# A change to a kernel

A Trainium2 kernel in raw Bass. Each change is traced through the code before it is run; then its result is given, and at the end why.

## The inputs

From the reference program:

~~~python
D_MODEL = 1024
BATCH = 1
SEQ = 512
DEPTH = 2
D_MIX = D_MODEL
N_DIRS = 2
DN_HEADS = 4
DN_DK = 128
DN_DV = 128
DN_KEY = DN_HEADS * DN_DK
DN_VAL = DN_HEADS * DN_DV
DN_CONV = 5
DN_CHUNK = 64
HY_WIDTH = D_MIX - DN_VAL
HY_ORDER = 2
HY_SHORT = 3
HY_EMB = 33
HY_FILTER_HIDDEN = 64
HY_DIRS = 2
HY_FAST_DECAY_PCT = 0.3
HY_SLOW_DECAY_PCT = 1.5
HY_DECAY_TARGET = 1e-2
D_FF = 2816
RMS_EPS = 1e-6
_O_Q = DN_KEY
_O_K = 2 * DN_KEY
_O_V = _O_K + DN_VAL
_O_Z = _O_V + DN_VAL
_O_B = _O_Z + N_DIRS * DN_HEADS
_O_A = _O_B + N_DIRS * DN_HEADS
D_IN = _O_A + 3 * HY_WIDTH
IN_SPLITS = (_O_Q, _O_K, _O_V, _O_Z, _O_B, _O_A)
N_MIXERS = 2
N_ATTN_LAYERS = (DEPTH + 1) // 2
N_POOL_LAYERS = DEPTH // 2
GRID_W = 64
EPS = 1e-6
HEAD_DIM = 64
N_HEADS = D_MODEL // HEAD_DIM
N_KV_HEADS = 4
GQA_GROUP = N_HEADS // N_KV_HEADS
Q_BLOCK = 128
ROPE_THETA = 10000.0
ROPE_PAIRS = HEAD_DIM // 4
QKV_DIM = (N_HEADS + 2 * N_KV_HEADS) * HEAD_DIM
POOL_WINDOWS = (2, 4, 8, 16)
MEM_LEN = 256
def setup_inputs(seed=0):
    out = dict(first_inputs(seed))
    for name, value in second_inputs(seed + 1).items():
        if name != "x":
            out[name + "_2"] = value
    return out
def setup_inputs(seed=0):
    import zlib
    import numpy as np
    out = dict(_drawn_inputs(seed))
    spreads = {}
    factors = {'ffn1_norm': 2.858,
     'dn_norm': 4.247,
     'hy_f_freq': 7.313,
     'hy_norm': 2.939,
     'ffn2_norm': 4.752,
     'attn_norm_2': 5.619,
     'attn_q_gain_2': 8.0,
     'attn_k_gain_2': 8.0,
     'xattn_norm_2': 7.494,
     'mem_norm_2': 5.213,
     'ffn_conv_b_2': 8.218,
     'pool_norm_2': 2.741,
     'pool_scale_2': 2.694,
     'ffn_norm_2': 3.156}
    for name, (base, spread) in spreads.items():
        noise = np.random.default_rng([zlib.crc32(name.encode()), seed]).standard_normal(out[name].shape)
        drawn = base * np.exp(spread * noise) if base else spread * noise
        out[name] = __import__('jax').numpy.asarray(drawn.astype(out[name].dtype))
    for name, factor in factors.items():
        out[name] = (out[name] * factor).astype(out[name].dtype)
    return out
~~~

## The kernel

This version passes the check below. Parts that the changes do not touch are left out, as marked.

~~~python
import math
from contextlib import ExitStack, contextmanager
import numpy as np
import concourse.bass as bass
from concourse import mybir
F32 = mybir.dt.float32
F32R = mybir.dt.float32r
ACT = mybir.ActivationFunctionType
ALU = mybir.AluOpType
AXIS = mybir.AxisListType
P = 128
T = 512
# ... lines 13 to 15 left out
TT = T // P
D_FF = 2816
NF = D_FF // P
HEADS = 4
DIRS = 2
# ... lines 21 to 53 left out
        self.block = nc.Block()
# ... lines 55 to 58 left out
    def sem(self, what):
        if what not in self.made:
            self.made[what] = self.ctx.enter_context(self.nc.semaphore(f"{self.name}_{what}"))
        return self.made[what]
    def sb(self, name, shape, dtype=F32):
        return self.ctx.enter_context(self.nc.sbuf_tensor(f"{self.name}_{name}", shape, dtype))
# ... lines 65 to 78 left out
    def sem(self, what):
        return self.stage.sem(self.prefix + what)
class Steps:
    def __init__(self, eng, sem):
        self.eng, self.sem, self.count, self.base = eng, sem, 0, 0
    def then_wait(self, ins):
        ins.then_inc(self.sem, 1)
        self.count += 1
        self.eng.wait_ge(self.sem, self.base + self.count)
    @contextmanager
    def loop(self, i, turns, per_turn):
        before, self.base, self.count = self.base + self.count, self.base + self.count + i * per_turn, 0
        yield
        assert self.count == per_turn, self.count
        self.base, self.count = before + turns * per_turn, 0
def over_heads(ap, n):
    return ap.unsqueeze(2).broadcast_to([P, ap.shape[1], n])
def for_heads(ap, heads=HEADS):
    return ap.unsqueeze(1).broadcast_to([P, heads, ap.shape[1]])
# ... lines 98 to 103 left out
    def __init__(self, nc, ctx, m, name, src, first, slots=(0, 1)):
        self.nc, self.m, self.src, self.first, self.slots = nc, m, src, first, slots
        self.loaded = [ctx.enter_context(nc.semaphore(f"{name}_early{slot}")) for slot in range(2)]
    def load(self, sp, S, turns=None):
# ... lines 108 to 111 left out
    def split_act(self, act, S, used=None):
# ... lines 113 to 125 left out
    def loads(self, sp, S, src, first, turns, base, width=UNIT):
# ... lines 127 to 137 left out
    def split_act(self, act, nc, S, slot, turn, width=UNIT):
# ... lines 139 to 141 left out
    def split_dve(self, dve, nc, S, slot, turn, width=UNIT):
# ... lines 143 to 149 left out
    square_dve(nc, m, steps, KD - 1, S.sem("squares"))
def square_dve(nc, m, steps, d, done=None):
    steps.then_wait(nc.vector.tensor_tensor(m.sq[:, :], m.x[:, d, :], m.x[:, d, :], ALU.mult))
    last = nc.vector.tensor_tensor(m.ssq[:, :], m.ssq[:, :], m.sq[:, :], ALU.add)
# ... lines 154 to 158 left out
    pe.wait_ge(S.sem("squares"), 1)
# ... lines 160 to 168 left out
def refine_rsqrt(nc, steps, y, root, square, tmp, eps=EPS):
    steps.then_wait(nc.vector.reciprocal(y, root))
    steps.then_wait(nc.vector.tensor_tensor(tmp, y, y, ALU.mult))
    steps.then_wait(nc.vector.scalar_tensor_tensor(tmp, square, eps, tmp, op0=ALU.add, op1=ALU.mult))
# ... lines 173 to 181 left out
def residual_dve(dve, nc, m, S, steps, d, psum, scale, gain, free=None):
    xd = m.x[:, d, :]
    nc.vector.scalar_tensor_tensor(xd, psum, scale, xd, op0=ALU.mult, op1=ALU.add).then_inc(S.sem("x_new"), 1)
# ... lines 185 to 191 left out
def pair_pe(pe, nc, m, S, ring, i, base, x_tiles, first=False, free="pair_free"):
# ... lines 193 to 205 left out
def free_banks(dve, S, free="pair_free"):
# ... lines 207 to 213 left out
        def _(sp):
            ring.loads(sp, S, w, first + 2, turns - 1, 1)
            then.load(sp, S, turns)
        @S.block.tensor
        def _(pe):
            for i in range(turns):
                pair_pe(pe, nc, m, S, ring, i, 0, lambda k: (m.o_hi[:, k, :], m.o_lo[:, k, :]))
# ... lines 221 to 248 left out
def ffn(nc, m, early, name, w_pair, pair_first, w_down, down_first, scale, gain, then, conv_column=None):
# ... lines 250 to 260 left out
        def _(sp):
            ring.loads(sp, S, w_pair, pair_first + 2, turns - 1, 1)
            ring.loads(sp, S, w_down, down_first, KD, turns, half_width)
            if then is not None:
                then.load(sp, S, turns + KD)
# ... lines 266 to 414 left out
        self.nc, self.name, self.at, self.end = nc, name, m.o_at, m.o_at + 2 * KD * T * 4
# ... lines 416 to 425 left out
        last = nc.tensor.matmul(m.bank[7][:, t:t + 1], ssq[:, t * P:(t + 1) * P], m.inv_d[:, 0:1],
                                start=True, stop=True)
# ... lines 428 to 434 left out
def rows_pe(pe, nc, m, S, ring, turn, banks, x_tile, tiles, waits=None, first=None):
# ... lines 436 to 453 left out
    scale = float(A_DIM) ** -0.5
    with ExitStack() as ctx:
        def sb(name, shape, dtype=F32):
            return ctx.enter_context(nc.sbuf_tensor("a_" + name, shape, dtype))
# ... lines 458 to 460 left out
        q_t = sb("q_t", [P, 8, T])
        k_t = sb("k_t", [P, A_KV, T])
# ... lines 463 to 475 left out
            def _(sp):
                sp.dma_start(rope[:, :, :, :], io["c_rope"]).then_inc(S.sem("tables"), 16)
                sp.dma_start(gain_qk[:, :, :, :], io["a_gain"]).then_inc(S.sem("tables"), 16)
                ring.loads(sp, S, io["w_qkv"], 2, 2, 1)
# ... lines 480 to 482 left out
                    pe.wait_ge(S.sem("squares"), 1)
# ... lines 484 to 497 left out
                        pe.wait_ge(S.sem("moved"), n - 3)
# ... lines 499 to 539 left out
                        .then_inc(S.sem("moved"), 1)
# ... lines 541 to 604 left out
            def _(sp):
                out_early.load(sp, S)
# ... lines 607 to 612 left out
            part = S.sb("part", [P, 4])
# ... lines 614 to 703 left out
def cross_attention(nc, m, io, i, early, gain, out_early, then):
    scale = float(X_DIM) ** -0.5
    mem_gain = column2(m, i, C2_MEM)
    H_T = lambda k: (m.h_hi[:, k, :], m.h_lo[:, k, :])
    with ExitStack() as ctx:
        def sb(name, shape, dtype=F32):
            return ctx.enter_context(nc.sbuf_tensor(f"x{i}_{name}", shape, dtype))
        o_region(nc, ctx, m, f"x{i}")
        q_t = sb("q_t", [P, KD, T])
        k_t = sb("k_t", [P, KD, MEM])
# ... lines 714 to 725 left out
            def _(sp):
                sp.dma_start(mem[:, :, :], io["mem_t"]).then_inc(S.sem("mem_loaded"), 16)
                ring.loads(sp, S, w, first + 2, 5, 1)
# ... lines 729 to 849 left out
            def _(sp):
                out_early.load(sp, S)
# ... lines 852 to 856 left out
            part = S.sb("part", [P, 4])
# ... lines 858 to 887 left out
                        last.then_inc(S.sem("o_done"), 1)
# ... lines 889 to 900 left out
                        act.wait_ge(S.sem("o_done"), 2 * h)
# ... lines 902 to 905 left out
                        act.wait_ge(S.sem("o_done"), 2 * h + c + 1)
# ... lines 907 to 943 left out
        def _(sp):
            sp.dma_start(share[:, :, :], io["c_share"]).then_inc(S.sem("share"), 16)
            then.load(sp, S)
# ... lines 947 to 961 left out
        def _(act):
            root_act(act, nc, m, S)
            for d in range(KD):
                act.wait_ge(S.sem("mapped"), min(KD, 2 * (d // 2) + 2))
                hidden_act(act, nc, m, S, d, gain)
                if d == KD // 2:
                    then.split_act(act, S, (S.sem("mapped"), KD))
# ... lines 969 to 997 left out
def mixer_in(nc, m, early, io, L, qkv_t, z_t, hy_t, gates):
    first = L * 14
    col = lambda at: m.cols[:, L * N_COLS + at:L * N_COLS + at + 1]
    with Stage(nc, f"mixin{L}") as S:
# ... lines 1002 to 1012 left out
        def _(sp):
            sp.dma_start(ba[:, :], io["w_ba"][L]).then_inc(S.sem("ba_loaded"), 16)
            ring.loads(sp, S, io["w_in"], first + 2, 6, 1)
            sp.dma_start(m.masks[:, :, :, :], io["c_masks"]).then_inc(S.sem("masks"), 16)
            sp.wait_ge(S.sem("masks"), 16)
# ... lines 1018 to 1071 left out
        def _(dve):
# ... lines 1073 to 1085 left out
            def taps(n):
                src = raw[:, n % 2, :]
# ... lines 1088 to 1099 left out
            for n in range(28):
                turn, slot, j = n // 4, n // 2 % 2, n % 2
                dve.wait_ge(S.sem(f"w_used{slot}" if j else f"tile_done{slot}"), turn + 1)
                dst = z_t[:, n - 12, :] if 12 <= n < 16 else raw[:, n % 2, :]
# ... lines 1104 to 1118 left out
def unit_length(nc, m, S, qkv_t):
    N = 2 * HEADS
    squares = m.normed
# ... lines 1122 to 1181 left out
            .then_inc(S.sem("to_end"), 1)
# ... lines 1183 to 1202 left out
        v.act.wait_ge(S.sem("to_end"), 1)
# ... lines 1204 to 1219 left out
def filters(nc, m, io, L, dft, spec, qkv_t, gates):
    with Stage(nc, f"filter{L}") as S:
# ... lines 1222 to 1233 left out
        unit, values = unit_length(nc, m, S, qkv_t), gate_values(nc, m, S, gates, L)
        both = nc.alloc_sbuf_tensor_at(f"filter{L}_both", [P, 2, TT, ORDERS * HY], F32, offset=m.o_at)
# ... lines 1236 to 1247 left out
        def _(pe):
# ... lines 1249 to 1263 left out
            for t in range(TT):
                for o in range(ORDERS):
# ... lines 1266 to 1268 left out
                    for d in range(DIRS):
                        src = (hid, late)[d]
# ... lines 1271 to 1276 left out
            for n in range(2 * ORDERS * 2):
                f, o, part = n // 4, n // 2 % 2, n % 2
# ... lines 1279 to 1308 left out
        def _(dve):
# ... lines 1310 to 1344 left out
            for t in range(TT):
                dve.wait_ge(S.sem(f"fade_loaded{t % 2}"), 16 * (t // 2 + 1))
                for o in range(ORDERS):
# ... lines 1348 to 1357 left out
                    nc.vector.tensor_tensor(both[:, 1, t, o * HY:(o + 1) * HY], tmp[:, 0, :], tmp[:, 1, :],
                                            ALU.subtract).then_inc(S.sem("combined"), 1)
                    dve.wait_ge(S.sem("combined"), n + 1)
            values.dve_last()
            for n in range(2 * ORDERS * 2):
                f, o, part = n // 4, n // 2 % 2, n % 2
# ... lines 1364 to 1369 left out
                nc.vector.tensor_tensor(at_mirror, a, b, ALU.subtract).then_inc(S.sem("spectrum_out"), 1)
def hyena(nc, m, L, hy_t, dft, spec):
    with Stage(nc, f"hyena{L}") as S:
        half = T // 2
        fold = S.sb("fold", [P, 2, 2, HY])
        gates = S.sb("gates", [P, ORDERS, TT, HY])
# ... lines 1376 to 1385 left out
        def _(pool):
            nc.gpsimd.tensor_copy(gates_back[:, :, :], hy_t[:, HYT:3 * HYT, half:T][:, :, ::-1])\
                .then_inc(S.sem("turned_back"), 1)
        @S.block.tensor
        def _(pe):
            for n in range(12):
# ... lines 1392 to 1397 left out
                for c in range(HYT):
                    if n < 4:
                        src = folded_t[:, n // 2, c, n % 2 * P:(n % 2 + 1) * P]
                    elif n % TT < 2:
                        src = hy_t[:, n // TT * HYT + c, n % TT * P:(n % TT + 1) * P]
                    else:
                        src = gates_back[:, (n // TT - 1) * HYT + c, (n % TT - 2) * P:(n % TT - 1) * P]
                    last = nc.tensor.transpose(m.bank[n % 4][:, c * P:(c + 1) * P], src, m.ident[:, :])
                last.then_inc(S.sem("rows_turned"), 1)
            for o in range(ORDERS):
# ... lines 1408 to 1421 left out
                for t in range(2):
                    if o:
                        pe.wait_ge(S.sem("unfolded"), t + 1)
                    for part in (1, 0):
# ... lines 1426 to 1432 left out
                        last.then_inc(S.sem(f"convolved{part}"), 1)
# ... lines 1434 to 1440 left out
        def _(act):
            for n in range(12):
                act.wait_ge(S.sem("rows_turned"), n + 1)
                dst = fold[:, n // 2, n % 2, :] if n < 4 else gates[:, n // TT - 1, n % TT, :]
                nc.scalar.activation(dst, m.bank[n % 4][:, :], ACT.Copy).then_inc(S.sem("rows_out"), 1)
# ... lines 1446 to 1459 left out
            for c in range(HYT):
                act.wait_ge(S.sem("weighted"), c + 1)
                nc.scalar.activation(m.o_hi[:, HYT + c, :], tmp[:, c, :], ACT.Copy).then_inc(S.sem("o_hi"), 1)
        @S.block.vector
        def _(dve):
# ... lines 1465 to 1468 left out
            for o in range(ORDERS):
# ... lines 1470 to 1485 left out
                for t in range(2):
# ... lines 1487 to 1493 left out
                    for i in range(2):
                        dst = tmp[:, 2 + i, :] if o == 0 else z[:, t + 2 * i, :]
# ... lines 1496 to 1509 left out
            for c in range(HYT + 1):
# ... lines 1511 to 1516 left out
                if c:
                    dve.wait_ge(S.sem("o_hi"), c)
                    nc.vector.tensor_tensor(m.o_lo[:, HYT + c - 1, :], tmp[:, c - 1, :],
                                            m.o_hi[:, HYT + c - 1, :].bitcast(F32), ALU.subtract)
def delta_rule(nc, m, L, z_t, qkv_t, gates, then):
    out = [nc.alloc_sbuf_tensor_at(f"delta{L}_out{l}", [P, HEADS, T], F32, offset=m.o_at + l * KD * T * 4)
           for l in range(DIRS)]
    with Stage(nc, f"delta{L}") as S:
        def lane_buffers(l):
# ... lines 1526 to 1759 stand in the diff
        gated = S.sb("gated", [P, HEADS, T])
        diag = S.sb("diag", [P, HEADS, TT, P])
        @S.block.sync
        def _(sp):
            then.load(sp, S)
        @S.block.tensor
        def _(pe):
            for h in range(HEADS):
# ... lines 1768 to 1773 left out
            for h in range(HEADS):
                pe.wait_ge(S.sem("diag"), h + 1)
                nc.tensor.matmul(m.bank[h][:, :], m.ones[:, :], diag[:, h, :, :], start=True, stop=True)\
                    .then_inc(S.sem("spread"), 1)
        @S.block.scalar
        def _(act):
# ... lines 1780 to 1785 left out
            for h in range(HEADS):
                act.wait_ge(S.sem("weighed"), h + 1)
                nc.scalar.activation(m.o_hi[:, h, :], gated[:, h, :], ACT.Copy).then_inc(S.sem("o_hi"), 1)
            then.split_act(act, S)
        @S.block.vector
        def _(dve):
# ... lines 1792 to 1805 left out
            dve.wait_ge(S.sem("gated"), HEADS)
            for h in range(HEADS + 1):
                if h < HEADS:
                    dve.wait_ge(S.sem("spread"), h + 1)
# ... lines 1810 to 1817 left out
SBUF_TOP = 224 * 1024 - 64
def persistent(nc, ctx):
    m = Group()
    def sb(name, shape, dtype=F32):
        return ctx.enter_context(nc.sbuf_tensor(name, shape, dtype))
# ... lines 1823 to 1840 left out
    m.ident = sb("ident", [P, P])
    m.ones = sb("ones", [P, P])
# ... lines 1843 to 1845 left out
    at = SBUF_TOP
    def top(name, shape, dtype=F32):
# ... lines 1848 to 1851 left out
        at = (at - size) // GRID * GRID
# ... lines 1853 to 1859 left out
    m.bank = [ctx.enter_context(nc.psum_tensor(f"bank{b}", [P, T], F32)) for b in range(8)]
# ... lines 1861 to 1863 left out
def column2(m, i, first):
    at = DEPTH * N_COLS + i * N_COLS2 + first
    return lambda k: m.cols[:, at + k:at + k + 1]
def begin(nc, m, io, gain, then):
    with Stage(nc, "begin") as S:
        @S.block.sync
        def _(sp):
            sp.dma_start(m.cols[:, :], io["cols"]).then_inc(S.sem("cols"), 16)
            for k in range(0, KD, 2):
                sp.dma_start(m.x[:, k:k + 2, :], io["x_t"][:, k:k + 2, :]).then_inc(S.sem(f"x_loaded{k // 2}"), 16)
            then.load(sp, S)
            sp.dma_start(m.ident[:, :], io["c_ident"]).then_inc(S.sem("consts"), 16)
            sp.dma_start(m.final[:, :], io["c_final"]).then_inc(S.sem("consts"), 16)
            sp.wait_ge(S.sem("consts"), 32)
        @S.block.gpsimd
        def _(pool):
            nc.gpsimd.memset(m.ones[:, :], 1.0)
            nc.gpsimd.memset(m.mean[:, :], 1.0 / D)
            nc.gpsimd.memset(m.inv_d[:, 0:1], 1.0 / D)
            nc.gpsimd.memset(m.inv_d[:, 1:2], 1.0 / P)
            nc.gpsimd.memset(m.inv_d[:, 2:3], 1.0)
            nc.gpsimd.memset(m.inv_d[:, 3:4], 0.0)
            nc.gpsimd.memset(m.eps[:, :], EPS)
        @S.block.scalar
        def _(act):
            act.wait_ge(S.sem("cols"), 16)
            for k in range(KD):
                if k % 2 == 0:
                    act.wait_ge(S.sem(f"x_loaded{k // 2}"), 16)
                nc.scalar.activation(m.h_hi[:, k, :], m.x[:, k, :], ACT.Copy, scale=gain(k)).then_inc(S.sem("next_h_hi"), 1)
            then.split_act(act, S)
# ... lines 1895 to 1906 left out
def final_norm(nc, m, io, name, which, gain=None, then=None, out=None):
# ... lines 1908 to 1910 left out
            def _(sp):
                then.load(sp, S)
        @S.block.tensor
        def _(pe):
            mean_square_pe(pe, nc, m, S)
        @S.block.scalar
        def _(act):
            root_act(act, nc, m, S)
            if out is None:
                for d in range(KD):
                    hidden_act(act, nc, m, S, d, gain)
                then.split_act(act, S)
# ... lines 1923 to 1940 left out
            def _(sp):
                for k in range(KD):
                    sp.wait_ge(S.sem("x_new"), k + 1)
                    sp.dma_start(out[:, k, :], m.x[:, k, :]).then_inc(S.sem("stored"), 16)
                sp.wait_ge(S.sem("stored"), 16 * KD)
def mixer(nc, m, io, L, early, gain, out_early, then):
    with ExitStack() as ctx:
        def sb(name, shape):
            return ctx.enter_context(nc.sbuf_tensor(f"mix{L}_" + name, shape, F32))
        o_region(nc, ctx, m, f"mix{L}")
        gates = Group()
        gates.raw, gates.tmp, gates.ea = sb("raw", [P, TT, 16]), sb("tmp", [P, 4, TT, 8]), sb("ea", [P, 8])
        gates.g, gates.beta = sb("g", [P, TT, 8]), sb("beta", [P, TT, 8])
# ... lines 1954 to 1960 stand in the diff
            def sb2(name, shape):
                return inner.enter_context(nc.sbuf_tensor(f"mix{L}_" + name, shape, F32))
            hy_t = sb2("hy_t", [P, 12, T])
            assert nc.sbuf_base <= m.arena_end, nc.sbuf_base
            mixer_in(nc, m, early, io, L, qkv_t, z_t, hy_t, gates)
            table = sb2("dft", [P, DFT_COLS])
            def view(at, n, w):
                return table[:, at:at + n * w].rearrange("p (a b) -> p a b", a=n)
# ... lines 1969 to 2023 left out
    return np.concatenate([_tiles(g), _tiles(u)], axis=2)
# ... lines 2025 to 2027 left out
def _rows(w):
    n = w.shape[1]
    return w.reshape(2, 4, P, n // T, T).transpose(3, 0, 2, 1, 4).reshape(-1, P, UNIT)
def _features(x):
    t, d = x.shape
# ... lines 2033 to 2038 stand in the diff
    r = np.arange(P)
# ... lines 2040 to 2047 stand in the diff
    def cos_sin(units, per_pi):
        angle = np.pi * (units % (2 * per_pi)) / per_pi
        return np.cos(angle), np.sin(angle)
    def tiled(a):
        return a.reshape(-1, P, a.shape[1]).transpose(1, 0, 2).reshape(P, -1)
# ... lines 2053 to 2055 left out
    c["c_dft"] = np.concatenate([tiled(a) for a in (lag_cos, lag_sin, plus, minus, plus.T / (2 * T), minus.T / (2 * T))],
                                1).astype(f32)
# ... lines 2058 to 2077 left out
    both = range(DEPTH)
# ... lines 2079 to 2132 left out
~~~

## The check

Each version is built for the chip and then run in the instruction-level simulator with its race detector on. The run must end, and the outputs must be finite and agree with the reference within bounds. A version can fail by a data race, a semaphore race, a deadlock, NaN or inf, wrong values, a read of memory that it has not written, or a refusal by the build. The simulator fills memory that was never written with NaN and refuses most reads of bytes that still belong to an earlier tile.

## Change 1, to the kernel above

~~~diff
--- before.py
+++ after.py
@@ -1526,234 +1526,321 @@
             b = Group()
             def sb(name):
                 return S.sb(f"{name}{l}", [P, HEADS, P])
-            b.into = S.sb(f"into{l}", [P, 3 * HEADS, P])
-            b.q_t, b.k_t = b.into[:, 0:HEADS, :], b.into[:, HEADS:2 * HEADS, :]
-            b.a, b.u = sb("a"), sb("u")
-            b.k_beta, b.k_end, b.v = sb("k_beta"), sb("k_end"), sb("v")
-            b.x2, b.x2_t = sb("x2"), sb("x2_t")
-            b.gaps = b.w_t = sb("gaps_w_t")
-            b.down = b.x4 = sb("down_x4")
-            b.across = b.x4_t = sb("across_x4_t")
-            b.grow = b.x8_t = sb("grow_x8_t")
-            b.near, b.far = sb("near"), sb("far")
-            b.attn, b.q_decayed = sb("attn"), sb("q_decayed")
+            b.gaps = b.a = b.far = sb("gaps_far")
+            b.down, b.across, b.near = sb("down"), sb("across"), sb("near")
+            b.attn = [sb("attn_even"), sb("attn_odd")]
+            b.grow = b.q_decayed = [sb("q_decayed_even"), sb("q_decayed_odd")]
+            b.k_end = [sb("k_end_even"), sb("k_end_odd")]
+            b.v = [sb("v_even"), sb("v_odd")]
             b.x, b.y = sb("x"), sb("y")
+            b.x2, b.x2_t, b.x4, b.x4_t = sb("x2"), sb("x2_t"), sb("x4"), sb("x4_t")
+            b.x8_t = b.v_new = sb("x8_t")
             b.p = [sb("p_even"), sb("p_odd")]
-            b.v_new, b.state = sb("v_new"), sb("state")
-            b.bank = [m.bank[3 * l + i] for i in range(3)] + [m.bank[6 + l]]
+            b.state = sb("state")
+            b.bank = [m.bank[3 * l + i] for i in range(3)]
+            b.ahead = m.bank[6 + l]
             return b
         lanes = [lane_buffers(l) for l in range(DIRS)]
         def heads(bank):
             return bank[:, :].rearrange("p (h n) -> p h n", h=HEADS)
         def chunk(l, n):
-            return n if l == 0 else 3 - n
+            return n if l == 0 else TT - 1 - n
+        def part(which, l, n):
+            c = chunk(l, n)
+            return qkv_t[:, which * HEADS:(which + 1) * HEADS, c * P:(c + 1) * P]
         def sem(what, l):
             return S.sem(f"{what}{l}")
-        @S.block.gpsimd
-        def _(pool):
-            with pool.Fori(0, TT) as n:
-                for l, b in enumerate(lanes):
-                    nc.gpsimd.tensor_copy(b.into[:, :, :], qkv_t[:, :, bass.ds(chunk(l, n) * P, P)])\
-                        .then_inc(sem("chunk_in", l), 1)
-                for l, b in enumerate(lanes):
-                    pool.wait_ge(sem("attn_raw", l), n + 1)
-                    nc.gpsimd.tensor_tensor(b.attn[:, :, :], b.attn[:, :, :], for_heads(m.masks[:, l, 0, :]), ALU.mult)\
-                        .then_inc(sem("attn", l), 1)
-                    pool.wait_ge(sem("exponentials", l), n + 1)
-                    nc.gpsimd.tensor_tensor(b.q_decayed[:, :, :], b.q_t[:, :, :], b.grow[:, :, :], ALU.mult)\
-                        .then_inc(sem("q_decayed", l), 1)
-                for l, b in enumerate(lanes):
-                    pool.wait_ge(sem("kk_qk", l), n + 1)
-                    pool.wait_ge(sem("v_rows", l), n + 1)
-                    pool.wait_ge(sem("q_decayed", l), n + 1)
         @S.block.tensor
         def _(pe):
+            def wait(what, l, n):
+                pe.wait_ge(sem(what, l), n + 1)
             def product(bank, lhs_t, rhs, stop_sem=None):
                 for h in range(HEADS):
                     last = nc.tensor.matmul(bank[:, h * P:(h + 1) * P], lhs_t[:, h, :], rhs[:, h, :],
                                             start=True, stop=True)
                 if stop_sem is not None:
                     last.then_inc(stop_sem, 1)
-            def turn(bank, src, stop_sem=None, at=0):
+            def turn(bank, src, stop_sem):
                 for h in range(HEADS):
-                    last = nc.tensor.transpose(bank[:, h * P:(h + 1) * P], src[:, at + h, :], m.ident[:, :])
-                if stop_sem is not None:
-                    last.then_inc(stop_sem, 1)
-            with pe.Fori(0, TT) as n:
-                def wait(what, l):
-                    pe.wait_ge(sem(what, l), n + 1)
-                for l, b in enumerate(lanes):
-                    wait("chunk_in", l)
-                    product(b.bank[0], b.k_t, b.k_t)
-                    product(b.bank[1], b.k_t, b.q_t, sem("kk_qk", l))
-                    wait("mask_g", l)
-                    pe.wait_ge(sem("o_out", l), n)
-                    nc.tensor.matmul(b.bank[3][:, :], m.ones[:, :], b.gaps[:, :, :], start=True, stop=True)\
+                    last = nc.tensor.transpose(bank[:, h * P:(h + 1) * P], src[:, h, :], m.ident[:, :])
+                last.then_inc(stop_sem, 1)
+            def spread(n):
+                for l, b in enumerate(lanes):
+                    wait("mask_g", l, n)
+                    if n >= 2:
+                        wait("o_out", l, n - 2)
+                    nc.tensor.matmul(b.ahead[:, :], m.ones[:, :], b.gaps[:, :, :], start=True, stop=True)\
                         .then_inc(sem("sum_spread", l), 1)
-                for l, b in enumerate(lanes):
-                    pe.wait_ge(sem("state", l), n)
-                    turn(b.bank[2], b.into, sem("k_rows", l), at=HEADS)
-                for l, b in enumerate(lanes):
-                    wait("near_far", l)
-                    turn(b.bank[0], b.near)
-                    turn(b.bank[1], b.far, sem("xy", l))
-                for l, b in enumerate(lanes):
-                    wait("k_scaled", l)
-                    turn(b.bank[2], b.into, sem("v_rows", l), at=2 * HEADS)
-                for l, b in enumerate(lanes):
-                    wait("xy_moved", l)
+            def key_products(n):
+                for l, b in enumerate(lanes):
+                    wait("grown", l, n)
+                    product(b.ahead, part(1, l, n), part(1, l, n), sem("kk", l))
+            def query_products(n):
+                for l, b in enumerate(lanes):
+                    wait("kk_beta", l, n)
+                    product(b.ahead, part(1, l, n), part(0, l, n), sem("kq", l))
+            def key_rows(n):
+                for l, b in enumerate(lanes):
+                    wait("attn", l, n)
+                    turn(b.ahead, part(1, l, n), sem("k_rows", l))
+            def value_rows(n):
+                for l, b in enumerate(lanes):
+                    wait("k_end", l, n)
+                    turn(b.ahead, part(2, l, n), sem("v_rows", l))
+            def near_turned(n):
+                for l, b in enumerate(lanes):
+                    wait("near_far", l, n)
+                    wait("v_beta", l, n)
+                    turn(b.ahead, b.near, sem("near_turned", l))
+            def far_turned(n):
+                for l, b in enumerate(lanes):
+                    wait("x_moved", l, n)
+                    turn(b.ahead, b.far, sem("far_turned", l))
+            def squares(n):
+                for l, b in enumerate(lanes):
+                    wait("y_moved", l, n)
                     product(b.bank[0], b.near, b.x)
                     product(b.bank[1], b.x, b.near, sem("x2_done", l))
-                for l, b in enumerate(lanes):
-                    wait("x2_moved", l)
+            for piece in (spread, key_products, query_products, key_rows, value_rows, near_turned, far_turned, squares):
+                piece(0)
+            for n in range(TT):
+                def ahead(piece):
+                    if n + 1 < TT:
+                        piece(n + 1)
+                for l, b in enumerate(lanes):
+                    wait("x2_moved", l, n)
                     product(b.bank[0], b.x2_t, b.x2)
                     product(b.bank[1], b.x2, b.x2_t, sem("x4_done", l))
-                    wait("p1", l)
+                    wait("p1", l, n)
                     product(b.bank[2], b.x2_t, b.p[0], sem("p2_done", l))
-                for l, b in enumerate(lanes):
-                    wait("x4_moved", l)
+                ahead(spread)
+                for l, b in enumerate(lanes):
+                    wait("x4_moved", l, n)
                     product(b.bank[0], b.x4, b.x4_t, sem("x8_done", l))
-                    wait("p2", l)
+                    wait("p2", l, n)
                     product(b.bank[2], b.x4_t, b.p[1], sem("p3_done", l))
-                for l, b in enumerate(lanes):
-                    wait("x8_moved", l)
-                    wait("p3", l)
+                ahead(key_products)
+                for l, b in enumerate(lanes):
+                    wait("x8_moved", l, n)
+                    wait("p3", l, n)
                     product(b.bank[2], b.x8_t, b.p[0], sem("p4_done", l))
-                for l, b in enumerate(lanes):
-                    wait("p4", l)
+                ahead(query_products)
+                for l, b in enumerate(lanes):
+                    wait("p4", l, n)
                     turn(b.bank[0], b.p[1], sem("p4_turned", l))
-                for l, b in enumerate(lanes):
-                    wait("p4_moved", l)
+                ahead(key_rows)
+                for l, b in enumerate(lanes):
+                    wait("p4_moved", l, n)
                     product(b.bank[0], b.x8_t, b.y)
                     product(b.bank[1], b.y, b.x8_t, sem("z_done", l))
-                for l, b in enumerate(lanes):
-                    wait("z_moved", l)
+                ahead(value_rows)
+                for l, b in enumerate(lanes):
+                    wait("z_moved", l, n)
                     product(b.bank[0], b.x4_t, b.x4)
                     product(b.bank[1], b.x4, b.x4_t, sem("z2_done", l))
                     product(b.bank[2], b.x4_t, b.p[1], sem("r1_done", l))
-                for l, b in enumerate(lanes):
-                    wait("z2_moved", l)
+                ahead(near_turned)
+                for l, b in enumerate(lanes):
+                    wait("z2_moved", l, n)
                     product(b.bank[0], b.x2, b.x2_t, sem("z4_done", l))
-                    wait("r1", l)
+                    wait("r1", l, n)
                     product(b.bank[2], b.x2_t, b.p[0], sem("r2_done", l))
-                for l, b in enumerate(lanes):
-                    wait("z4_moved", l)
-                    wait("r2", l)
+                ahead(far_turned)
+                for l, b in enumerate(lanes):
+                    wait("state", l, n)
+                    product(b.bank[1], part(1, l, n), b.state, sem("ks_done", l))
+                for l, b in enumerate(lanes):
+                    wait("z4_moved", l, n)
+                    wait("r2", l, n)
                     product(b.bank[2], b.x4_t, b.p[1], sem("r3_done", l))
                 for l, b in enumerate(lanes):
-                    wait("r3", l)
-                    product(b.bank[0], b.p[0], b.v)
-                    product(b.bank[1], b.k_beta, b.p[0], sem("uw_done", l))
-                for l, b in enumerate(lanes):
-                    wait("uw_moved", l)
-                    product(b.bank[0], b.w_t, b.state, sem("ws_done", l))
-                for l, b in enumerate(lanes):
-                    wait("v_new", l)
-                    wait("attn", l)
-                    wait("q_decayed", l)
+                    wait("r3", l, n)
+                    wait("wanted", l, n)
+                    product(b.bank[2], b.p[0], b.v[n % 2], sem("v_done", l))
+                ahead(squares)
+                for l, b in enumerate(lanes):
+                    wait("v_moved", l, n)
+                    wait("q_decayed", l, n)
+                    if n + 1 < TT:
+                        wait("y_moved", l, n + 1)
                     for h in range(HEADS):
-                        o = b.bank[3][:, h * P:(h + 1) * P]
-                        nc.tensor.matmul(o, b.state[:, h, :], b.q_decayed[:, h, :], start=True, stop=False)
-                        nc.tensor.matmul(o, b.v_new[:, h, :], b.attn[:, h, :], start=False, stop=True)
-                    product(b.bank[2], b.k_end, b.v_new, sem("o_done", l))
+                        o = b.ahead[:, h * P:(h + 1) * P]
+                        nc.tensor.matmul(o, b.state[:, h, :], b.q_decayed[n % 2][:, h, :], start=True, stop=False)
+                        nc.tensor.matmul(o, b.v_new[:, h, :], b.attn[n % 2][:, h, :], start=False, stop=True)
+                    product(b.bank[2], b.k_end[n % 2], b.v_new, sem("o_done", l))
         @S.block.scalar
         def _(act):
-            with act.Fori(0, TT) as n:
-                def wait(what, l):
-                    act.wait_ge(sem(what, l), n + 1)
-                def move(dst, bank):
-                    return nc.scalar.activation(dst[:, :, :], heads(bank), ACT.Copy)
-                for l, b in enumerate(lanes):
-                    wait("gap_signs", l)
-                    nc.scalar.activation(b.down[:, :, :], b.down[:, :, :], ACT.Exp, scale=-1.0)
-                    nc.scalar.activation(b.across[:, :, :], b.across[:, :, :], ACT.Exp)
-                    nc.scalar.activation(b.grow[:, :, :], heads(b.bank[3]), ACT.Exp).then_inc(sem("exponentials", l), 1)
-                for moved, done, moves in (
-                        ("xy_moved", "xy", lambda b: ((b.x, 0), (b.y, 1))),
-                        ("x2_moved", "x2_done", lambda b: ((b.x2, 0), (b.x2_t, 1))),
-                        ("x4_moved", "x4_done", lambda b: ((b.x4, 0), (b.x4_t, 1))),
-                        ("x8_moved", "x8_done", lambda b: ((b.x8_t, 0),)),
-                        ("p4_moved", "p4_turned", lambda b: ((b.x8_t, 0),)),
-                        ("z_moved", "z_done", lambda b: ((b.x4, 0), (b.x4_t, 1))),
-                        ("z2_moved", "z2_done", lambda b: ((b.x2, 0), (b.x2_t, 1))),
-                        ("z4_moved", "z4_done", lambda b: ((b.x4_t, 0),)),
-                        ("uw_moved", "uw_done", lambda b: ((b.u, 0), (b.w_t, 1)))):
-                    for l, b in enumerate(lanes):
-                        wait(done, l)
-                        if moved == "z4_moved":
-                            wait("r1_done", l)
-                        if moved == "x8_moved":
-                            wait("q_decayed", l)
-                        for dst, i in moves(b):
-                            last = move(dst, b.bank[i])
-                        last.then_inc(sem(moved, l), 1)
+            def wait(what, l, n):
+                act.wait_ge(sem(what, l), n + 1)
+            def move(dst, bank):
+                return nc.scalar.activation(dst[:, :, :], heads(bank), ACT.Copy)
+            def grown(n):
+                for l, b in enumerate(lanes):
+                    wait("gaps", l, n)
+                    nc.scalar.activation(b.grow[n % 2][:, :, :], heads(b.ahead), ACT.Exp).then_inc(sem("grown", l), 1)
+            def exponentials(n):
+                for l, b in enumerate(lanes):
+                    wait("gap_signs", l, n)
+                    nc.scalar.activation(b.across[:, :, :], b.across[:, :, :], ACT.Exp).then_inc(sem("across", l), 1)
+                    nc.scalar.activation(b.down[:, :, :], b.down[:, :, :], ACT.Exp, scale=-1.0)\
+                        .then_inc(sem("down", l), 1)
+            def near_moved(n):
+                for l, b in enumerate(lanes):
+                    wait("near_turned", l, n)
+                    move(b.x, b.ahead).then_inc(sem("x_moved", l), 1)
+            def far_moved(n):
+                for l, b in enumerate(lanes):
+                    wait("far_turned", l, n)
+                    move(b.y, b.ahead).then_inc(sem("y_moved", l), 1)
+            def squares_moved(n):
+                for l, b in enumerate(lanes):
+                    wait("x2_done", l, n)
+                    move(b.x2, b.bank[0])
+                    move(b.x2_t, b.bank[1]).then_inc(sem("x2_moved", l), 1)
+            def moves(done, moved, n, pairs):
+                for l, b in enumerate(lanes):
+                    wait(done, l, n)
+                    for dst, i in pairs(b):
+                        last = move(dst, b.bank[i])
+                    last.then_inc(sem(moved, l), 1)
+            for piece in (grown, exponentials, near_moved, far_moved, squares_moved):
+                piece(0)
+            for n in range(TT):
+                def ahead(piece):
+                    if n + 1 < TT:
+                        piece(n + 1)
+                moves("x4_done", "x4_moved", n, lambda b: ((b.x4, 0), (b.x4_t, 1)))
+                ahead(grown)
+                moves("x8_done", "x8_moved", n, lambda b: ((b.x8_t, 0),))
+                ahead(exponentials)
+                moves("p4_turned", "p4_moved", n, lambda b: ((b.x8_t, 0),))
+                moves("z_done", "z_moved", n, lambda b: ((b.x4, 0), (b.x4_t, 1)))
+                moves("z2_done", "z2_moved", n, lambda b: ((b.x2, 0), (b.x2_t, 1)))
+                ahead(near_moved)
+                moves("z4_done", "z4_moved", n, lambda b: ((b.x4_t, 0),))
+                ahead(far_moved)
+                moves("v_done", "v_moved", n, lambda b: ((b.v_new, 2),))
+                ahead(squares_moved)
         @S.block.vector
         def _(dve):
             steps = Steps(dve, S.sem("dve_steps"))
+            def wait(what, l, n):
+                dve.wait_ge(sem(what, l), n + 1)
+            def columns(values, l, n):
+                return values[:, chunk(l, n), 4 * l:4 * l + 4]
+            def masked_steps(n):
+                for l, b in enumerate(lanes):
+                    if n:
+                        wait("y_moved", l, n - 1)
+                    nc.vector.tensor_tensor(b.gaps[:, :, :], for_heads(m.masks[:, l, 0, :]),
+                                            over_heads(columns(gates.g, l, n), P), ALU.mult)\
+                        .then_inc(sem("mask_g", l), 1)
+            def gaps(n):
+                for l, b in enumerate(lanes):
+                    wait("sum_spread", l, n)
+                    nc.vector.tensor_tensor(b.gaps[:, :, :], heads(b.ahead),
+                                            over_heads(columns(gates.sum, l, n), P), ALU.subtract)\
+                        .then_inc(sem("gaps", l), 1)
+                for l, b in enumerate(lanes):
+                    wait("gaps", l, n)
+                    nc.vector.tensor_tensor(b.across[:, :, :], b.gaps[:, :, :], for_heads(m.masks[:, l, 3, :]), ALU.min)
+                    nc.vector.tensor_scalar(b.down[:, :, :], b.gaps[:, :, :], 0.0, None, ALU.max)\
+                        .then_inc(sem("gap_signs", l), 1)
+            def keys_beta(n):
+                for l, b in enumerate(lanes):
+                    wait("kk", l, n)
+                    wait("gap_signs", l, n)
+                    nc.vector.tensor_tensor(b.a[:, :, :], heads(b.ahead), over_heads(columns(gates.beta, l, n), P),
+                                            ALU.mult).then_inc(sem("kk_beta", l), 1)
+            def attention_part(n):
+                for l, b in enumerate(lanes):
+                    wait("kq", l, n)
+                    wait("across", l, n)
+                    nc.vector.tensor_tensor(b.attn[n % 2][:, :, :], heads(b.ahead), b.across[:, :, :], ALU.mult)\
+                        .then_inc(sem("attn", l), 1)
+            def near_far(n):
+                for l, b in enumerate(lanes):
+                    wait("down", l, n)
+                    wait("kk_beta", l, n)
+                    steps.then_wait(nc.vector.tensor_tensor(b.a[:, :, :], b.a[:, :, :], b.down[:, :, :], ALU.mult))
+                    steps.then_wait(nc.vector.tensor_tensor(b.near[:, :, :], b.a[:, :, :],
+                                                            for_heads(m.masks[:, l, 1, :]), ALU.mult))
+                    nc.vector.tensor_tensor(b.far[:, :, :], b.a[:, :, :], for_heads(m.masks[:, l, 2, :]), ALU.mult)\
+                        .then_inc(sem("near_far", l), 1)
+            def keys_end(n):
+                for l, b in enumerate(lanes):
+                    wait("k_rows", l, n)
+                    nc.vector.tensor_tensor(b.k_end[n % 2][:, :, :], heads(b.ahead),
+                                            over_heads(columns(gates.to_end, l, n), P), ALU.mult)\
+                        .then_inc(sem("k_end", l), 1)
+            def queries(n):
+                for l, b in enumerate(lanes):
+                    wait("grown", l, n)
+                    nc.vector.tensor_tensor(b.q_decayed[n % 2][:, :, :], part(0, l, n), b.grow[n % 2][:, :, :], ALU.mult)\
+                        .then_inc(sem("q_decayed", l), 1)
+            def values_beta(n):
+                for l, b in enumerate(lanes):
+                    wait("v_rows", l, n)
+                    nc.vector.tensor_tensor(b.v[n % 2][:, :, :], heads(b.ahead), over_heads(columns(gates.beta, l, n), P),
+                                            ALU.mult).then_inc(sem("v_beta", l), 1)
+            def first_factor(n):
+                for l, b in enumerate(lanes):
+                    wait("x_moved", l, n)
+                    nc.vector.tensor_tensor(b.p[0][:, :, :], for_heads(m.ident[:, :]), b.x[:, :, :], ALU.subtract)\
+                        .then_inc(sem("p1", l), 1)
+            def level(n, what, to, sign):
+                for l, b in enumerate(lanes):
+                    wait(what + "_done", l, n)
+                    nc.vector.tensor_tensor(b.p[to][:, :, :], b.p[1 - to][:, :, :], heads(b.bank[2]), sign)\
+                        .then_inc(sem(what, l), 1)
+            def wanted(n):
+                for l, b in enumerate(lanes):
+                    wait("ks_done", l, n)
+                    wait("v_beta", l, n)
+                    for h in range(HEADS):
+                        c = gates.beta_exp[:, chunk(l, n), 4 * l + h:4 * l + h + 1]
+                        last = nc.vector.scalar_tensor_tensor(b.v[n % 2][:, h, :], b.bank[1][:, h * P:(h + 1) * P], c,
+                                                              b.v[n % 2][:, h, :], op0=ALU.mult, op1=ALU.add)
+                    last.then_inc(sem("wanted", l), 1)
+            def state(n):
+                for l, b in enumerate(lanes):
+                    wait("o_done", l, n)
+                    for h in range(HEADS):
+                        last = nc.vector.scalar_tensor_tensor(
+                            b.state[:, h, :], b.state[:, h, :],
+                            gates.exp_last[:, chunk(l, n), 4 * l + h:4 * l + h + 1],
+                            b.bank[2][:, h * P:(h + 1) * P], op0=ALU.mult, op1=ALU.add)
+                    last.then_inc(sem("state", l), 1)
+                    c = chunk(l, n)
+                    nc.vector.tensor_copy(out[l][:, :, c * P:(c + 1) * P], heads(b.ahead)).then_inc(sem("o_out", l), 1)
             for l, b in enumerate(lanes):
-                steps.then_wait(nc.vector.memset(b.state[:, :, :], 0.0))
-            with dve.Fori(0, TT) as n:
-                def wait(what, l):
-                    dve.wait_ge(sem(what, l), n + 1)
-                def columns(values, l):
-                    return values[:, chunk(l, n), 4 * l:4 * l + 4]
-                with steps.loop(n, TT, DIRS * 3):
-                    for l, b in enumerate(lanes):
-                        nc.vector.tensor_tensor(b.gaps[:, :, :], for_heads(m.masks[:, l, 0, :]),
-                                                over_heads(columns(gates.g, l), P), ALU.mult)\
-                            .then_inc(sem("mask_g", l), 1)
-                    for l, b in enumerate(lanes):
-                        wait("sum_spread", l)
-                        steps.then_wait(nc.vector.tensor_tensor(b.gaps[:, :, :], heads(b.bank[3]),
-                                                                over_heads(columns(gates.sum, l), P), ALU.subtract))
-                        nc.vector.tensor_scalar(b.down[:, :, :], b.gaps[:, :, :], 0.0, None, ALU.max)
-                        nc.vector.tensor_scalar(b.across[:, :, :], b.gaps[:, :, :], 0.0, None, ALU.min)\
-                            .then_inc(sem("gap_signs", l), 1)
-                    for l, b in enumerate(lanes):
-                        wait("kk_qk", l)
-                        steps.then_wait(nc.vector.tensor_tensor(b.a[:, :, :], heads(b.bank[0]),
-                                                                over_heads(columns(gates.beta, l), P), ALU.mult))
-                        wait("exponentials", l)
-                        nc.vector.tensor_tensor(b.attn[:, :, :], heads(b.bank[1]), b.across[:, :, :], ALU.mult)\
-                            .then_inc(sem("attn_raw", l), 1)
-                        steps.then_wait(nc.vector.tensor_tensor(b.a[:, :, :], b.a[:, :, :], b.down[:, :, :], ALU.mult))
-                        nc.vector.tensor_tensor(b.near[:, :, :], b.a[:, :, :], for_heads(m.masks[:, l, 1, :]), ALU.mult)
-                        nc.vector.tensor_tensor(b.far[:, :, :], b.a[:, :, :], for_heads(m.masks[:, l, 2, :]),
-                                                ALU.mult).then_inc(sem("near_far", l), 1)
-                    for l, b in enumerate(lanes):
-                        wait("k_rows", l)
-                        nc.vector.tensor_tensor(b.k_beta[:, :, :], heads(b.bank[2]),
-                                                over_heads(columns(gates.beta_exp, l), P), ALU.mult)
-                        nc.vector.tensor_tensor(b.k_end[:, :, :], heads(b.bank[2]),
-                                                over_heads(columns(gates.to_end, l), P), ALU.mult)\
-                            .then_inc(sem("k_scaled", l), 1)
-                    for l, b in enumerate(lanes):
-                        wait("v_rows", l)
-                        nc.vector.tensor_tensor(b.v[:, :, :], heads(b.bank[2]), over_heads(columns(gates.beta, l), P),
-                                                ALU.mult)
-                    for l, b in enumerate(lanes):
-                        wait("xy_moved", l)
-                        nc.vector.tensor_tensor(b.p[0][:, :, :], for_heads(m.ident[:, :]), b.x[:, :, :],
-                                                ALU.subtract).then_inc(sem("p1", l), 1)
-                    for level, (what, sign) in enumerate((("p2", ALU.add), ("p3", ALU.add), ("p4", ALU.add),
-                                                          ("r1", ALU.subtract), ("r2", ALU.add), ("r3", ALU.add))):
-                        for l, b in enumerate(lanes):
-                            wait(what + "_done", l)
-                            nc.vector.tensor_tensor(b.p[(level + 1) % 2][:, :, :], b.p[level % 2][:, :, :],
-                                                    heads(b.bank[2]), sign).then_inc(sem(what, l), 1)
-                    for l, b in enumerate(lanes):
-                        wait("ws_done", l)
-                        nc.vector.tensor_tensor(b.v_new[:, :, :], b.u[:, :, :], heads(b.bank[0]), ALU.subtract)\
-                            .then_inc(sem("v_new", l), 1)
-                    for l, b in enumerate(lanes):
-                        wait("o_done", l)
-                        for h in range(HEADS):
-                            last = nc.vector.scalar_tensor_tensor(
-                                b.state[:, h, :], b.state[:, h, :], gates.exp_last[:, chunk(l, n), 4 * l + h:4 * l + h + 1],
-                                b.bank[2][:, h * P:(h + 1) * P], op0=ALU.mult, op1=ALU.add)
-                        last.then_inc(sem("state", l), 1)
-                        nc.vector.tensor_copy(out[l][:, :, bass.ds(chunk(l, n) * P, P)], heads(b.bank[3]))\
-                            .then_inc(sem("o_out", l), 1)
+                nc.vector.memset(b.state[:, :, :], 0.0).then_inc(sem("state", l), 1)
+            steps.then_wait(nc.vector.tensor_scalar(gates.beta_exp[:, :, :], gates.beta_exp[:, :, :], -1.0, None, ALU.mult))
+            for piece in (masked_steps, gaps, keys_beta, attention_part, keys_end, near_far, values_beta, queries,
+                          first_factor):
+                piece(0)
+            for n in range(TT):
+                def ahead(piece):
+                    if n + 1 < TT:
+                        piece(n + 1)
+                ahead(masked_steps)
+                level(n, "p2", 1, ALU.add)
+                ahead(gaps)
+                level(n, "p3", 0, ALU.add)
+                ahead(keys_beta)
+                level(n, "p4", 1, ALU.add)
+                ahead(attention_part)
+                ahead(keys_end)
+                ahead(near_far)
+                ahead(values_beta)
+                ahead(queries)
+                level(n, "r1", 0, ALU.subtract)
+                level(n, "r2", 1, ALU.add)
+                wanted(n)
+                level(n, "r3", 0, ALU.add)
+                ahead(lambda n: [dve.wait_ge(sem("v_done", l), n) for l in range(DIRS)])
+                ahead(first_factor)
+                state(n)
     with Stage(nc, f"delta_out{L}") as S:
         both = S.sb("both", [P, HEADS, T])
         sqs = S.sb("sqs", [P, HEADS, T])
@@ -1954,7 +2041,7 @@
         gates.sum, gates.last, gates.to_end = sb("sum", [P, TT, 8]), sb("last", [P, TT, 8]), sb("to_end", [P, TT, 8])
         gates.exp_sum, gates.exp_last = sb("exp_sum", [P, TT, 8]), sb("exp_last", [P, TT, 8])
         gates.beta_exp = sb("beta_exp", [P, TT, 8])
-        m.masks = sb("masks", [P, DIRS, 3, P])
+        m.masks = sb("masks", [P, DIRS, 4, P])
         qkv_t = sb("qkv_t", [P, 12, T])
         z_t = sb("z_t", [P, HEADS, T])
         with ExitStack() as inner:
@@ -2033,6 +2120,7 @@
     return x.T.reshape(d // P, P, t).transpose(1, 0, 2)
 def _columns(v):
     return v.reshape(-1, P).T
+NEVER = -1e30
 def _constants():
     f32 = np.float32
     c = {"c_ident": np.eye(P, dtype=f32)}
@@ -2040,8 +2128,9 @@
     same = (r[:, None] // 16) == (r[None] // 16)
     upper = r[:, None] <= r[None]
     below, above = r[:, None] > r[None], r[:, None] < r[None]
-    c["c_masks"] = np.stack([np.stack([upper, below & same, below & ~same]),
-                             np.stack([upper.T, above & same, above & ~same])]).astype(f32).transpose(2, 0, 1, 3)
+    c["c_masks"] = np.stack([np.stack([upper, below & same, below & ~same, np.where(upper, 0, NEVER)]),
+                             np.stack([upper.T, above & same, above & ~same, np.where(upper.T, 0, NEVER)])])\
+        .astype(f32).transpose(2, 0, 1, 3)
     n, g = np.arange(T), np.arange(P)
     f = np.concatenate([2 * g, 2 * g + 1, T - 1 - 2 * g, T - 2 - 2 * g])
     lags = np.concatenate([n[::2], n[1::2]])
~~~

### Trace

1. The diff in order.
 - `lane_buffers`: `into`, `u`, `k_beta` go. `gaps = a = far` share bytes, as do `grow = q_decayed` (two parities) and `x8_t = v_new`. `attn`, `k_end`, `v` get parities. `bank` is 3 banks, and `ahead` is `m.bank[6 + l]`.
 - `chunk` uses `TT - 1 - n`; `part` slices `qkv_t`. The gpsimd block goes.
 - Tensor: unrolled loop over TT = 4. Eight preparation pieces of turn n+1 are threaded into turn n, and a `ks_done` product replaces the `uw`/`ws` ones.
 - Scalar: the matching moves, with pieces for n+1. The `r1_done` and `q_decayed` waits go.
 - Vector: takes over the masks and q_decayed, negates `beta_exp`, adds `wanted`, and puts `first_factor(n+1)` before `state(n)`.
 - `m.masks` goes from 3 to 4 masks per direction; `c_masks` gains a 0 / -1e30 mask.

2. Space. Buffers of [P, 4, 128] F32 take 2 KiB per partition. Before, a lane held 24 of them (`into` counts 3); after, it holds gaps, down, across, near (4), attn, q_decayed, k_end, v (8), x, y (2), x2, x2_t, x4, x4_t, x8_t (5), p (2), state (1) = 22. Two lanes save 8 KiB, and masks add 2·128·4 = 1 KiB. The arena assertion in `mixer` sees only that 1 KiB, and its slack is not printed.

3. Mask value. `min(gaps, mask3)` gives min(gap, 0) on the kept side and -1e30 elsewhere, and Exp of that is 0. `down` is max(gap, 0) and is scaled by -1. Both stay finite, so attn equals the old masked product.

4. Algebra. Old: v_new = T(βv) − (T·k_beta)S. New: `ks_done` gives K·S in bank 1; `wanted` adds it, scaled by the negated `beta_exp`, onto βv; then `product(b.bank[2], b.p[0], b.v[n % 2])` applies T. These are equal. The negation is followed by `steps.then_wait` before any read, so no stale scalar operand arises there.

5. The `gaps`/`a`/`far` alias. `masked_steps(n)` waits for `y_moved` ≥ n, after `far_turned(n-1)` was read and moved. `gaps` overwrites after `sum_spread`. `keys_beta` waits for its own `gap_signs`. In `near_far`, `a` and `near` each pass `then_wait` before `far` is written in place. All ordered.

6. Parity buffers. ACT writes `grow[0]` for n=2 after `gaps` ≥ 3, which follows `sum_spread` ≥ 3, and spread(2) waits `o_out` ≥ 1, which follows the PE read of `q_decayed[0]` in turn 0. `v[n%2]`, `k_end` and `attn` of turn 2 are written during turn 1, after waits on PE work queued behind turn 0's products. PE matmuls complete in program order, so these hold.

7. `x8_t`/`v_new`. `v_new` is moved in after `v_done`, behind the `z_done` products that last read `x8_t`. The next `x8_t` is moved after `x8_done` of turn n+1, behind the PE's `v_new` reads. Is the dropped `r1_done` wait missed for `x4_t`? `z4_done` is issued after the r1 product on the same PE, so it covers that.

8. Bank `ahead`, lane 0: spread(n+1) waits `o_out` ≥ n; kk waits `grown`; kq waits `kk_beta`; k_rows waits `attn`; v_rows waits `k_end`; near waits `v_beta`; far waits `x_moved`; o waits `y_moved(n+1)`. In turn 3 no spread runs, so does o(3) overrun the copy of turn 2? It needs `v_moved` ≥ 4, behind `r3` ≥ 4, which VectorE issues after that copy on its strict FIFO. That is ordered.

9. Banks 0 and 1. x4 waits `x2_moved`, x8 waits `x4_moved`, p4_turned goes after `x8_moved`, z waits `p4_moved`, z2 waits `z_moved`, z4 waits `z2_moved`. ks into bank 1 comes after `z2_moved`. squares(n+1) writes bank 0 after `z4_moved` and bank 1 after `wanted`. Each earlier reader is waited for.

10. Bank 2 within a turn. p2 is read by DVE, then p3 is written after wait p2. Likewise p4 after p3, r1 after p4 (waited before `p4_turned`), r2 after r1, r3 after r2, v after r3, and o_done's product after `v_moved`. Good inside one turn.

11. Bank 2 across turns 0 and 1. At the end of turn 0 the PE issues `product(b.bank[2], b.k_end[n % 2], b.v_new, sem("o_done", l))`. DVE reads it in `state(0)`: `wait("o_done", l, n)`, then four `scalar_tensor_tensor` with `b.bank[2][:, h * P:(h + 1) * P]`. The next PE write to that bank is in turn 1: `product(b.bank[2], b.x2_t, b.p[0], sem("p2_done", l))`. What stands before it?
 - `wait("x2_moved", l, 1)`: ACT `squares_moved(1)`, which waits `x2_done` ≥ 2. PE squares(1) came before o(0), so this says nothing of state(0).
 - `wait("p1", l, 1)`: DVE `first_factor(1)`. The vector body reads `ahead(first_factor)` and then `state(n)`, so `p1` reaches 2 before state(0) starts.
 - The x4 products in between write only banks 0 and 1.

12. Does another wait cover it indirectly? `wait("state", l, n)` with n=1 stands after `ahead(far_turned)`, far below p2. The `o_out` ≥ 1 wait is in spread(2), after p2. `v_moved(0)` and `y_moved(1)` precede o(0) itself. Nothing remains. In the old code the k_rows turn waited `state` ≥ n before touching bank 2; that wait has gone with its block.

13. Timing. After o_done for lane 0, the PE does lane 1's o products (12 matmuls), then 8 for lane 0's x4, then p2 into bank 2. For lane 1 only lane 0's turn-1 products and its own x4 come between. DVE must run eight STT reads over two lanes plus a 512-column PSUM copy in between. The pair is unordered on every schedule, and it is a PE write against a VectorE read of one bank in the same quadrants. The same happens at turns 1→2 and 2→3.

14. Deadlock. PE, ACT and DVE pieces were walked for turn 0: spread(1) needs `mask_g` ≥ 2, given before p2; kk(1) needs `grown`, after the x4 move; kq(1) needs `kk_beta`, after p3; k_rows(1) needs `attn`, after p4; v_rows(1) needs `k_end`; ks(0) needs `state` ≥ 1 from the memset; `first_factor(1)` waits `v_done` ≥ 1, reached after r3 and wanted. No cycle. Each semaphore has one incrementing engine, with rising targets.

15. Weighing. Space, aliases, parity buffers and the `ahead` bank hold. The fault is bank 2 between `state(n)` and the p2 product of turn n+1, with no ordering wait because `p1` is given before `state(n)`. The race detector should report it at turn 1, before any output comparison. Wrong state values could follow, but later. Forecast: a data race.

Verdict before the run: it fails with a data race (chance of passing: 4 in 100).

### Result

The version failed with a data race.

~~~text
PsumBankConflict: PSUM bank conflict (core 0): PE WRITE(bank2) and the earlier DVE READ(bank2) both use PSUM bank 2, partitions 0-31, and nothing orders them: the earlier instruction is DVE instruction #570 and engine PE is only synchronized with DVE instructions through #565.
Prior Instruction I-4224 : DVE TensorScalarPtr out=[dt.float32@delta0_state0_set+384:[[512, 128], [1, 128]]] in=[dt.float32@delta0_state0_set+384:[[512, 128], [1, 128]], dt.float32@mix0_exp_last_set+3:[[32, 128], [1, 1]], dt.float32@bank2_set+384:[[512, 128], [1, 128]]] op0=AluOpType.mult reverse0=False op1=AluOpType.add reverse1=False apply_transpose=False is_tensor_scalar_addr=False is_scalar_tensor_tensor=True is_tensor_tensor_scan=False negate_second_output=False  update:S[delta0_state0]++1
Current Instruction I-3078 :  PE Matmult wait:S[delta0_p10]>=2 out=[dt.float32@bank2_set:[[512, 128], [1, 128]]] in=[dt.float32@delta0_p_even0_set:[[512, 128], [1, 128]], dt.float32@delta0_x2_t0_set:[[512, 128], [1, 128]]] start_tensor_calc=True stop_tensor_calc=True tile_size=(128, 128) tile_position=(0, 0) 
~~~

## Trying a fix

Step 11 found this. The PE write waiting on `delta0_p10` ≥ 2 is lane 0's p2 product of turn 1; DVE #570 is `state(0)`'s head-3 read, at bank2+384. PE's knowledge stops at #565, fitting lane 0's `first_factor(1)`. A `state` wait before p2 supplies the order.

~~~diff
--- before.py
+++ after.py
@@ -1613,4 +1613,5 @@
                     product(b.bank[1], b.x2, b.x2_t, sem("x4_done", l))
                     wait("p1", l, n)
+                    wait("state", l, n)
                     product(b.bank[2], b.x2_t, b.p[0], sem("p2_done", l))
                 ahead(spread)
~~~

The memset gives `state` 1 and `state(n-1)` gives n+1, on its last read of bank 2, so both lanes' p2 products now follow those reads in every turn. No cycle arises: `state(n-1)` needs only `o_done`, which PE issues a turn earlier. The later `state` wait before `ks_done` stays harmless. Memory is unchanged. What remains is a fault in later turns or a numerical miss that this early stop hid; the other banks and aliases recount as ordered. Chance of passing: 88 in 100.

The patched version passed the check.

The pass confirms that `wait("state", l, n)` closes the bank 2 race at each of the three turn changes without a deadlock, and the check found no second fault behind it; the patched version was not run on a chip. It cures the fault. While lane 0's p2 product waits for `state`, lane 1's x4 products queue behind it. The later `state` wait before `ks_done` is now redundant.

## Why change 1 failed

The rule is the checker's, and also that of the Trainium skill's page on PSUM: two engines that use one bank and quadrant must be kept apart by a semaphore. Before the change, the `state` wait ahead of the `k_rows` transposes did this for bank 2. By that page a chip overlapping them raises `PSUM_COLLISION` and may return wrong data; a p2 product landing first would also corrupt the state. A chip run of this version: not run.

The trace in hindsight. The forecast was right. Steps 11 and 12 decided it, and both hold. Recounted and holding: 24 against 22 buffers per lane, 8 KiB saved, 1 KiB of masks, 12 matmuls and then 8 between for lane 0, eight reads over two lanes. The pass of the patched version supports the closures of steps 5 to 10 and 14 (aliases, parity buffers, `ahead`, banks 0 and 1, bank 2 inside a turn, no deadlock) in the simulator only. Step 2 left the arena slack open because its lines are not printed; the build got through, so it fits.

To carry over. When work for the next turn is hoisted ahead of this turn's last reads on the same engine, check for each PSUM bank that a semaphore wait, in front of the next writer or earlier in a chain that leads to it, orders that writer after those reads. Where a block was removed, see whether it carried such a wait.
